# A change to a kernel

A Trainium2 kernel in Tile for eight cores. Each change is traced through the code before it is run; then its result is given, and at the end why.

## The inputs

From the reference program:

~~~python
D_MODEL = 2048
BATCH = 1
SEQ = 1024
DEPTH = 2
CHUNK = 64
WINDOW = 128
WINDOW_CHUNKS = WINDOW // CHUNK
HEAD_DIM = 64
N_Q_HEADS = 16
N_KV_HEADS = 2
Q_PER_KV = N_Q_HEADS // N_KV_HEADS
D_ATTN = N_Q_HEADS * HEAD_DIM
D_KV = N_KV_HEADS * HEAD_DIM
D_RNN = 1024
N_RNN_BLOCKS = 16
RNN_BLOCK = D_RNN // N_RNN_BLOCKS
D_MIX = D_ATTN + D_RNN
D_IN = D_ATTN + 2 * D_KV + D_ATTN + D_RNN + D_RNN
CONV_WIDTH = 4
LRU_C = 8.0
ROPE_THETA = 10000.0
EPS = 1e-6
NEG_INF = -1e30
kernel_name = "hymba_swa_sink_rglru_hybrid"
_drawn_inputs = setup_float32
def setup_float32(seed: int = 0) -> dict:
    key = jax.random.key(0)
    ks = jax.random.split(key, 16)
    f32 = jnp.float32
    x = jax.random.normal(ks[0], (BATCH, SEQ, D_MODEL), f32)
    norm_gain = 1.0 + 0.01 * jax.random.normal(ks[1], (DEPTH, D_MODEL), f32)
    w_in = jax.random.normal(ks[2], (DEPTH, D_MODEL, D_IN), f32) * D_MODEL ** -0.5
    conv_w = jax.random.normal(ks[3], (DEPTH, CONV_WIDTH, D_RNN), f32) * CONV_WIDTH ** -0.5
    conv_b = 0.01 * jax.random.normal(ks[4], (DEPTH, D_RNN), f32)
    w_rgate = jax.random.normal(ks[5], (DEPTH, N_RNN_BLOCKS, RNN_BLOCK, RNN_BLOCK), f32) * RNN_BLOCK ** -0.5
    b_rgate = 0.01 * jax.random.normal(ks[6], (DEPTH, D_RNN), f32)
    w_igate = jax.random.normal(ks[7], (DEPTH, N_RNN_BLOCKS, RNN_BLOCK, RNN_BLOCK), f32) * RNN_BLOCK ** -0.5
    b_igate = 0.01 * jax.random.normal(ks[8], (DEPTH, D_RNN), f32)
    a_c = jax.random.uniform(ks[9], (DEPTH, D_RNN), f32, minval=0.9, maxval=0.999)
    a0 = a_c ** (1.0 / LRU_C)
    lru_param = jnp.log(a0) - jnp.log1p(-a0)
    sinks = jax.random.normal(ks[10], (DEPTH, N_Q_HEADS), f32)
    w_out = jax.random.normal(ks[11], (DEPTH, D_MIX, D_MODEL), f32) * D_MIX ** -0.5
    final_gain = 1.0 + 0.01 * jax.random.normal(ks[12], (D_MODEL,), f32)
    return {"x": x, "norm_gain": norm_gain, "w_in": w_in, "conv_w": conv_w, "conv_b": conv_b,
            "w_rgate": w_rgate, "b_rgate": b_rgate, "w_igate": w_igate, "b_igate": b_igate,
            "lru_param": lru_param, "sinks": sinks, "w_out": w_out, "final_gain": final_gain}
def setup_float32(seed=0):
    import zlib
    import numpy as np
    out = dict(_drawn_inputs(seed))
    spreads = {}
    factors = {'norm_gain': 8.0,
     'b_rgate': 8.0,
     'b_igate': 8.0,
     'sinks': 8.0,
     'final_gain': 33.621,
     'conv_b': 3.488}
    for name, (base, spread) in spreads.items():
        noise = np.random.default_rng([zlib.crc32(name.encode()), seed]).standard_normal(out[name].shape)
        drawn = base * np.exp(spread * noise) if base else spread * noise
        out[name] = __import__('jax').numpy.asarray(drawn.astype(out[name].dtype))
    for name, factor in factors.items():
        out[name] = (out[name] * factor).astype(out[name].dtype)
    return out
def setup_inputs():
    return {k: jnp.asarray(v).astype(jnp.bfloat16) for k, v in setup_float32(0).items()}
~~~

## The kernel

This version passes the check below. Parts that the changes do not touch are left out, as marked.

~~~python
from contextlib import ExitStack
import ml_dtypes
import numpy as np
from concourse import bass, mybir
from concourse.libnrt import (
    PhysicalAddress,
    get_dma_mask_from_physical,
    logical_to_physical_core_id,
)
from concourse.kernels.custom_comms.operand import DstId, remote_transfer
F32 = mybir.dt.float32
F16 = mybir.dt.float16
BF16 = mybir.dt.bfloat16
AF = mybir.ActivationFunctionType
OP = mybir.AluOpType
AX = mybir.AxisListType
POOL = mybir.EngineType.Pool
PE = mybir.EngineType.PE
DVE = mybir.EngineType.DVE
ACT = mybir.EngineType.Activation
NK = 16
TOK = 256
HALO = 64
EXT = TOK + HALO
SC = 64.0
EPS = 1e-6
def input_shard_spec():
    return {
        "conv_w": (None, None, "hbm"),
        "conv_b": (None, "hbm"),
        "w_rgate": (None, "hbm", None, None),
        "b_rgate": (None, "hbm"),
        "w_igate": (None, "hbm", None, None),
        "b_igate": (None, "hbm"),
        "lru_param": (None, "hbm"),
        "sinks": (None, "hbm"),
        "final_gain": ("hbm",),
    }
# ... lines 39 to 64 left out
def _targets(arm):
    me = arm.logical % 128
    rank = me % 8
    par = arm.node_id_4 & 1
    src = logical_to_physical_core_id(me, par, trn_type="TRN2")
    def to(r):
        dst = logical_to_physical_core_id(me - rank + r, par, trn_type="TRN2")
        pa = PhysicalAddress.from_phys(dst, node_id=arm.node_id_4)
        return DstId(rid=pa.rid, pnc=pa.pnc), get_dma_mask_from_physical(src, dst)
    return rank, to
def kernel(tc, ins, outs):
# ... lines 76 to 89 left out
    with ExitStack() as es:
        cst = es.enter_context(tc.sbuf_pool(name="cst", bufs=1))
# ... lines 92 to 95 left out
        def bank(shape=(512,), dt=F32):
            return psp.tile([128, *shape], dt, name="pb", tag="pb")
        def pair():
            return bank((2, TOK))
        cbuf = [act.tile([128, 8, 8], F32, name=f"cbuf{l}") for l in range(2)]
        rp = [act.tile([128, 4, TOK], F16, name=f"rp{c}") for c in range(4)]
        rh = [
            [act.tile([128, 4, HALO], F16, name=f"rh{c}_{s}") for s in range(2)]
            for c in range(4)
        ]
        rmix = [act.tile([128, 4, TOK], F16, name=f"rmix{i}") for i in range(2)]
        ssb = [act.tile([128, 8, 2], F32, name=f"ssb{t}") for t in range(2)]
# ... lines 108 to 111 left out
        identb = cst.tile([128, 128], BF16, name="identb")
        nc.scalar.dma_start(out=identb[:], in_=eye_d[:, :])
        prowl = cst.tile([8, 128], BF16, name="prowl")
        nc.scalar.dma_start(out=prowl[:], in_=ins["lru_param"].rearrange("l (t p) -> (l t) p", p=128))
        prow1 = cst.tile([32, 128], BF16, name="prow1")
        nc.scalar.dma_start(out=prow1[:], in_=ins["norm_gain"].rearrange("l (t p) -> (l t) p", p=128))
        flags = cst.tile([128, 8], F32, name="flags")
# ... lines 119 to 121 left out
        xs = [act.tile([128, 2048], BF16, name=f"xs{i}", tag="big", bufs=3) for i in range(3)]
        xrows = x.rearrange("b s d -> (b s) d")
        halo_off = ((g_s + 3) % 4) * 256 + 192
        def load_x(cs):
            nc.sync.dma_start(out=xs[0][0:64, cs], in_=xrows[bass.ds(halo_off, 64), cs])
            nc.sync.dma_start(out=xs[1][:, cs], in_=xrows[bass.ds(g_s * 256, 128), cs])
            nc.sync.dma_start(out=xs[2][:, cs], in_=xrows[bass.ds(g_s * 256 + 128, 128), cs])
        load_x(slice(0, 512))
        prow2 = cst.tile([56, 128], BF16, name="prow2")
        nc.gpsimd.dma_start(out=prow2[0:32, :], in_=ins["conv_w"].rearrange("l k (t p) -> (l k t) p", p=128))
        for i, nm in enumerate(("conv_b", "b_rgate", "b_igate")):
            nc.gpsimd.dma_start(
                out=prow2[32 + 8 * i : 40 + 8 * i, :], in_=ins[nm].rearrange("l (t p) -> (l t) p", p=128)
            )
        def wslot(shape):
            return wp.tile([128, *shape], BF16, name="w8", tag="w8", bufs=8)
        def load_xr(l):
            src = w_in[l].rearrange("(k p) e -> p k e", p=128)
            step = 2 - l
            ts = []
            for h in range(2):
                t = wslot((8, 512))
                for k in range(0, 8, step):
                    if l == 0 and h == 0 and k in (2, 4):
                        load_x(slice(512, 1024) if k == 2 else slice(1024, 2048))
                    nc.sync.dma_start(
                        out=t[:, k : k + step, :],
                        in_=src[:, 8 * h + k : 8 * h + k + step, bass.ds(f_s * 512 + 2304, 512)],
                    )
                ts.append(t)
            return ts
        def load_cols(l, col):
            src = w_in[l].rearrange("(k p) e -> p k e", p=128)
            step = 8 if l == 0 else 2
            ts = []
            for h in range(2):
                t = wslot((16, 256))
                for k in range(0, 16, step):
                    nc.sync.dma_start(
                        out=t[:, k : k + step, :],
                        in_=src[:, k : k + step, bass.ds(f_s * 512 + col + 256 * h, 256)],
                    )
                ts.append(t)
            return ts
        def load_kv(l):
            src = w_in[l].rearrange("(k p) e -> p k e", p=128)
            t = wp.tile([128, NK, 2, 64], BF16, name="wkv", tag="wkv")
            for a in range(2):
                nc.sync.dma_start(out=t[:, :, a, :], in_=src[:, :, bass.ds(f_s * 64 + 1024 + 128 * a, 64)])
            return t.rearrange("p k a c -> p k (a c)")
        mats = cst.tile([128, 512], F16, name="mats")
        rotm, p1m, p2m, ident = (mats[:, i * 128 : (i + 1) * 128] for i in range(4))
        onesb = cst.tile([128, 512], BF16, name="onesb")
        nc.vector.memset(onesb[:], 1.0)
        gw = []
        for nm in ("w_rgate", "w_igate"):
            t = cst.tile([128, 8, 128], BF16, name=nm + "_sb")
            nc.vector.memset(t[:], 0.0)
            gw.append(t)
        ones32 = cst.tile([128, 128], F32, name="ones32")
        nc.vector.memset(ones32[:], 1.0)
        nhalf = cst.tile([128, 4], F32, name="nhalf")
        nc.vector.memset(nhalf[:], -0.5)
        epsb = cst.tile([128, 1], F32, name="epsb")
        nc.vector.memset(epsb[:], EPS / (SC * SC))
        ss = cst.tile([128, 4], F32, name="ss")
        nc.vector.memset(ss[:], 1.0)
        ssh = cst.tile([128, 2, 2], F32, name="ssh")
        nc.vector.memset(ssh[:], 1.0)
        for b in ssb:
            nc.vector.memset(b[:], 1.0)
        for b in cbuf:
            nc.vector.memset(b[:], 0.0)
            nc.vector.memset(b[:, 1:4, 0:4], 1.0)
        sinkb = cst.tile([128, 2, 4], BF16, name="sinkb")
        fgain = cst.tile([128, 1024], BF16, name="fgain")
        def load_small():
            nc.sync.dma_start(out=mats[:], in_=mats_d[:, :])
            for t, nm in zip(gw, ("w_rgate", "w_igate")):
                for h in range(2):
                    src = ins[nm].rearrange("l (t h) i j -> h i (l t) j", h=2)[h]
                    nc.sync.dma_start(out=t[h * 64 : (h + 1) * 64, :, h * 64 : (h + 1) * 64], in_=src)
            for h in range(2):
                src = ins["sinks"].rearrange("l (p h) -> h l p", h=2)[h]
                nc.sync.dma_start(out=sinkb[h * 64 : (h + 1) * 64, :, :], in_=src.partition_broadcast(64))
        W = []
        cosT = cst.tile([128, EXT], F32, name="cosT")
        sinT = cst.tile([128, EXT], F32, name="sinT")
        mask32 = tmp.tile([128, 128], F32, name="mask32", tag="part")
        for l in range(2):
            d = {}
            d["xr"] = load_xr(l)
            d["kv"] = load_kv(l)
            if l == 0:
                nc.sync.dma_start(out=cosT[:], in_=cos_d[:, bass.ds(g_s * 256, EXT)])
                nc.sync.dma_start(out=sinT[:], in_=sin_d[:, bass.ds(g_s * 256, EXT)])
                load_small()
                nc.sync.dma_start(
                    out=mask32[:], in_=mask_d.rearrange("r p c -> (r p) c")[bass.ds(sp_pid * 128, 128), :]
                )
            d["q"] = load_cols(l, 0)
            if l == 1:
                nc.sync.dma_start(out=fgain[:], in_=ins["final_gain"][:].partition_broadcast(128))
            d["ga"] = load_cols(l, 1280)
            d["gr"] = load_cols(l, 3328)
            d["o"] = []
            if l == 0:
                for c in range(4):
                    t = wslot((8, 512))
                    for part in range(4):
                        row = f_s * 512 + 1024 * (part // 2) + 256 * (part % 2)
                        src = w_out[0, bass.ds(row, 256), c * 512 : c * 512 + 512]
                        nc.sync.dma_start(
                            out=t[:, 2 * part : 2 * part + 2, :], in_=src.rearrange("(k p) e -> p k e", p=128)
                        )
                    d["o"].append(t)
            else:
                for off in (f_s * 512, f_s * (-512) + 512, f_s * 512 + 1024, f_s * (-512) + 1536):
                    t = wslot((4, 1024))
                    src = w_out[1, bass.ds(off, 512), bass.ds(f_s * 1024, 1024)].rearrange("(k p) e -> p k e", p=128)
                    for part in range(4):
                        nc.sync.dma_start(out=t[:, part, :], in_=src[:, part, :])
                    d["o"].append(t)
            W.append(d)
        NSEM = 8
# ... lines 247 to 249 left out
        ) as cc:
            sems = list(cc.sems)
            def xfer(dst_id, mask, sem, src, dst):
                return remote_transfer(
                    dst_ids=[dst_id], dma_engine_mask=mask, remote_sem=sem.sem, src=src, dst=dst
                )
            def send_carry(l, cown):
# ... lines 257 to 272 left out
            def send_part(c, part, ph):
# ... lines 274 to 285 left out
                cc.wait_inc(sem, 16, acquire=[rp[c][:], rh[c][0][:], rh[c][1][:]])
            def send_partner(sem, src, dst):
                for arm in tc.SwitchCoreId([POOL], n=512):
                    rank, to = _targets(arm)
                    did, legal = to(rank ^ 1)
                    assert legal == 0xFFFF
                    cc.remote_dma_fused([xfer(did, legal, sem, src[:], dst[:])])
                cc.wait_inc(sem, 16, acquire=[dst[:]])
# ... lines 294 to 302 left out
            par = cst.tile([128, 96], F32, name="par")
# ... lines 304 to 306 left out
            gs = cst.tile([128, 16], F32, name="gs")
            nc.vector.tensor_scalar(out=gs[:], in0=gain[:, 0:16], scalar1=1.0 / SC, scalar2=None, op0=OP.mult)
            spa = cst.tile([128, 8], F32, name="spa")
# ... lines 310 to 312 left out
            hT = act.tile([128, NK, EXT], F16, name="hT0", tag="hT")
            xT = act.tile([128, NK, TOK], BF16, name="xT")
            def halo_mask(cs):
                nc.vector.tensor_scalar(
                    out=xs[0][0:64, cs], in0=xs[0][0:64, cs], scalar1=flags[0:64, 0:1], scalar2=None, op0=OP.mult
                )
            halo_mask(slice(0, 512))
            def transposes(k2):
                ps = bank((1024,), BF16)
                pv = ps[:, 0 : 2 * EXT].rearrange("p (a t) -> p a t", a=2)
                for j in range(2):
                    cs = slice((k2 + j) * 128, (k2 + j + 1) * 128)
                    nc.tensor.transpose(pv[:, j, 0:64], xs[0][0:64, cs], identb[0:64, 0:64])
                    nc.tensor.transpose(pv[:, j, 64:192], xs[1][:, cs], identb[:])
                    nc.tensor.transpose(pv[:, j, 192:320], xs[2][:, cs], identb[:])
                for j in range(2):
                    k = k2 + j
                    nc.scalar.activation(out=hT[:, k, :], in_=pv[:, j, :], func=AF.Copy, scale=gs[:, k : k + 1])
                nc.vector.tensor_copy(out=xT[:, k2 : k2 + 2, :], in_=pv[:, :, 64:320])
            def rstd_cols(ssum, c):
                ms = tmp.tile([128, 4], F32, name="ms", tag="ms")
                nc.vector.tensor_scalar(
                    out=ms[:, 0:3], in0=ssum, scalar1=c, scalar2=EPS / (SC * SC), op0=OP.mult, op1=OP.add,
                )
                rs = tmp.tile([128, 4], F32, name="rs", tag="rs")
                nc.gpsimd.tensor_tensor(out=rs[:, 0:3], in0=ms[:, 0:3], in1=nhalf[:, 0:3], op=OP.pow)
                dgs = []
                for i in range(3):
                    dg = tmp.tile([128, 128], F32, name="dg", tag="dg", bufs=3)
# ... lines 342 to 346 left out
            def rstd_rows(dgs):
                ps = bank()
                for dg, n, o in zip(dgs, (64, 128, 128), (0, 64, 192)):
                    nc.tensor.matmul(ps[:, o : o + n], lhsT=ones32[0:n, :], rhs=dg[0:n, 0:n], start=True, stop=True)
                rr16 = act.tile([128, EXT], F16, name="rr16", tag="rr16")
                nc.vector.tensor_copy(out=rr16[:], in_=ps[:, 0:EXT])
                return rr16, ps
            def rope_tables(ps):
                cosr = act.tile([128, EXT], F32, name="cosr", tag="cosr")
                sinr = act.tile([128, EXT], F32, name="sinr", tag="sinr")
                nc.vector.tensor_tensor(out=sinr[:], in0=ps[:, 0:EXT], in1=sinT[:], op=OP.mult)
                nc.vector.tensor_tensor(out=cosr[:], in0=ps[:, 0:EXT], in1=cosT[:], op=OP.mult)
                return cosr, sinr
            def sqrt_table():
                warm = tmp.tile([128, 4], F32, name="warm", tag="warm")
                nc.scalar.activation(out=warm[:], in_=ones32[:, 0:4], func=AF.Sqrt)
            def tanh_table():
                warm = tmp.tile([128, 4], F32, name="warm", tag="warm")
                nc.scalar.activation(out=warm[:], in_=nhalf[:], func=AF.Tanh)
            def xr_mm(xps, w, k):
                for m in range(4):
                    nc.tensor.matmul(
                        xps[m][:, 0:260], lhsT=w["xr"][k // 8][:, k % 8, m * 128 : (m + 1) * 128],
                        rhs=hT[:, k, 60:320], start=(k == 0), stop=(k == NK - 1),
                    )
            def kv_mm(kvps, wkv, k):
                nc.tensor.matmul(
                    kvps[:, 0:EXT], lhsT=wkv[:, k, :], rhs=hT[:, k, :], start=(k == 0), stop=(k == NK - 1)
                )
            def sinks_and_mask():
                sink = cst.tile([128, 2, 4], F32, name="sink")
                nsink = cst.tile([128, 2, 4], F32, name="nsink")
                nc.vector.tensor_copy(out=sink[:], in_=sinkb[:])
                nc.vector.tensor_scalar(out=nsink[:], in0=sink[:], scalar1=-1.0, scalar2=None, op0=OP.mult)
                maskb = cst.tile([128, 128], BF16, name="maskb")
                nc.vector.tensor_copy(out=maskb[:], in_=mask32[:])
                return sink, nsink, maskb
            def conv_params():
                pp2 = bank((56,), BF16)
                nc.tensor.transpose(pp2[:], prow2[:], identb[0:56, 0:56])
                nc.vector.tensor_copy(out=par[:, 32:88], in_=pp2[:])
            def diag_part(t, l, lo, hi, eng):
                for i in range(lo, hi):
                    eng.tensor_scalar(
                        out=t[:, i, :], in0=identb[:], scalar1=par[:, 32 + l * 16 + i : 33 + l * 16 + i],
                        scalar2=1.0 / 128.0, op0=OP.mult, op1=OP.mult,
                    )
            def gate_params():
                bh = cst.tile([128, 16], F32, name="bh")
                nc.vector.tensor_scalar(out=bh[:], in0=par[:, 72:88], scalar1=0.5, scalar2=None, op0=OP.mult)
                pl = par[:, 88:96]
                spm = cst.tile([128, 8], F32, name="spm")
                nc.vector.tensor_scalar(out=spm[:], in0=pl, scalar1=-1.0, scalar2=0.0, op0=OP.mult, op1=OP.max)
                sp4 = cst.tile([128, 8], F32, name="sp4")
                nc.vector.tensor_tensor(out=sp4[:], in0=spm[:], in1=spa[:], op=OP.add)
                nsp4 = cst.tile([128, 8], F32, name="nsp4")
                nc.vector.tensor_scalar(out=nsp4[:], in0=sp4[:], scalar1=-4.0, scalar2=None, op0=OP.mult)
                nc.vector.tensor_scalar(out=sp4[:], in0=sp4[:], scalar1=4.0, scalar2=None, op0=OP.mult)
                gf1 = cst.tile([128, 16], F32, name="gf1")
# ... lines 406 to 408 left out
                cbs = cst.tile([128, 8], F32, name="cbs")
                nc.vector.tensor_scalar(out=cbs[:], in0=par[:, 64:72], scalar1=1.0 / 128.0, scalar2=None, op0=OP.mult)
                return bh, sp4, nsp4, gf1, cbs
            for l in range(2):
                w = W[l]
                kv = act.tile([128, EXT], F16, name="kv", tag="kv")
                xraw = tmp.tile([128, 4, 260], F16, name="xraw", tag="xraw", bufs=1)
                xr16 = tmp.tile([128, 4, 260], F16, name="xr16", tag="xr16", bufs=1)
                def xr_copy():
                    for m in range(4):
                        nc.scalar.activation(out=xraw[:, m, :], in_=xps[m][:, 0:260], func=AF.Copy)
                def kv_copy():
                    nc.scalar.activation(out=kv[:], in_=kvps[:, 0:EXT], func=AF.Copy)
                def scale_xr():
                    for m in range(4):
                        nc.vector.tensor_tensor(out=xr16[:, m, :], in0=xraw[:, m, :], in1=rr16[:, 60:320], op=OP.mult)
                def q_copy(ps):
                    q16 = tmp.tile([128, 2, TOK], F16, name="q16", tag="q16")
                    nc.scalar.activation(out=q16[:], in_=ps[:], func=AF.Copy)
                    return q16
                if l == 0:
                    diag = cst.tile([128, 16, 128], BF16, name="diag0", tag="diag")
                    transposes(0)
                    transposes(2)
                    halo_mask(slice(512, 1024))
                    xps = [bank() for _ in range(4)]
                    def sq_half(j, h):
                        i, n = (0, 64) if j == 0 else (2, 128)
                        cs = slice(1024 * h, 1024 * h + 1024)
                        junk = act.tile([128, 1024], BF16, name="junk", tag="jk")
                        nc.vector.scalar_tensor_tensor(
                            out=junk[0:n], in0=xs[i][0:n, cs], scalar=1.0, in1=xs[i][0:n, cs],
                            op0=OP.mult, op1=OP.mult, accum_out=ssh[0:n, h, j : j + 1],
                        )
                    for k in range(0, NK, 2):
# ... lines 444 to 450 left out
                        if k == 4:
                            junk = act.tile([128, 2048], BF16, name="junk2", tag="x2s")
                            nc.scalar.activation(out=junk[:], in_=xs[1][:], func=AF.Square, accum_out=ss[:, 1:2])
                        if k == 8:
                            nc.vector.tensor_tensor(out=ss[:, 0:3:2], in0=ssh[:, 0, :], in1=ssh[:, 1, :], op=OP.add)
                            dgs = rstd_cols(ss[:, 0:3], 1.0 / (2048.0 * SC * SC))
                            bh, sp4, nsp4, gf1, cbs = gate_params()
                        xr_mm(xps, w, k)
                        xr_mm(xps, w, k + 1)
                        if k == 0:
                            transposes(4)
                            halo_mask(slice(1024, 2048))
                    xr_copy()
                    tanh_table()
                    rr16, rps = rstd_rows(dgs)
                    scale_xr()
                    kvps = bank()
                    for k in range(NK):
                        kv_mm(kvps, w["kv"], k)
                    kv_copy()
                    cosr, sinr = rope_tables(rps)
                else:
                    xps = [bank() for _ in range(4)]
                    kvps = bank()
                    qa = pair()
                    def qa_mm(ks):
                        for j in range(2):
                            for k in ks:
                                nc.tensor.matmul(
                                    qa[:, j, :], lhsT=w["q"][0][:, k, j * 128 : (j + 1) * 128],
                                    rhs=hT[:, k, 64:320], start=(j == 0 and k == 0), stop=(j == 1 and k == NK - 1),
                                )
# ... lines 483 to 488 left out
                    for k in range(12, NK):
                        xr_mm(xps, w, k)
                    sps = bank()
                    for k in range(4):
                        nc.tensor.matmul(
                            sps[:, 0:EXT], lhsT=onesb[:, 0:128], rhs=sq[0][:, k, :], start=(k == 0), stop=(k == 3)
                        )
                    rt = tmp.tile([128, EXT], F32, name="rt", tag="t2")
                    nc.scalar.activation(
                        out=rt[:], in_=sps[:, 0:EXT], func=AF.Sqrt, scale=1.0 / 2048.0, bias=epsb[:, 0:1]
                    )
                    xr_copy()
# ... lines 501 to 506 left out
                    rr16 = act.tile([128, EXT], F16, name="rr16", tag="rr16")
                    nc.vector.reciprocal(out=rt[:], in_=rt[:])
                    nc.vector.tensor_copy(out=rr16[:], in_=rt[:])
                    scale_xr()
                    cosr = act.tile([128, EXT], F32, name="cosr", tag="cosr")
                    sinr = act.tile([128, EXT], F32, name="sinr", tag="sinr")
                    nc.vector.tensor_tensor(out=sinr[:], in0=sinT[:], in1=rt[:], op=OP.mult)
                    nc.vector.tensor_tensor(out=cosr[:], in0=cosT[:], in1=rt[:], op=OP.mult)
                    x2_sel(3, x2h)
                qT = act.tile([128, 4, TOK], F16, name="qT", tag="qT")
                def rope_1(q16):
                    cb = cosr[:, 64:320].unsqueeze(1).to_broadcast([128, 2, TOK])
                    t1 = tmp.tile([128, 2, TOK], F32, name="t1", tag="t1")
                    nc.gpsimd.tensor_tensor(out=t1[:], in0=q16[:], in1=cb, op=OP.mult)
                    return t1
                def rope_2(q16):
                    rps = pair()
                    nc.tensor.matmul(rps[:], lhsT=rotm, rhs=q16[:], start=True, stop=True)
                    sb = sinr[:, 64:320].unsqueeze(1).to_broadcast([128, 2, TOK])
                    t2 = tmp.tile([128, 2, TOK], F32, name="t2", tag="t2")
                    nc.vector.tensor_tensor(out=t2[:], in0=rps[:], in1=sb, op=OP.mult)
                    return t2
                def q_add(t1, t2, h):
                    nc.vector.tensor_tensor(out=qT[:, 2 * h : 2 * h + 2, :], in0=t1[:], in1=t2[:], op=OP.add)
                xc = act.tile([128, 4, TOK], F16, name="xc", tag="xc")
                def conv(h):
                    ps = pair()
                    for j in range(2):
                        m = 2 * h + j
                        for kk in range(4):
                            nc.tensor.matmul(
                                ps[:, j, :], lhsT=diag[:, kk * 4 + m, :], rhs=xr16[:, m, kk + 1 : kk + 257],
                                start=(kk == 0), stop=(kk == 3),
                            )
                    for j in range(2):
                        m = 2 * h + j
                        nc.scalar.activation(
                            out=xc[:, m, :], in_=ps[:, j, :], func=AF.Identity,
                            bias=cbs[:, l * 4 + m : l * 4 + m + 1],
                        )
                sT = tmp.tile([128, 4], F32, name="sT", tag="sT")
                a_t = act.tile([128, 4, TOK], F32, name="a_t", tag="big", bufs=3)
                yv = act.tile([128, 4, TOK], F32, name="yv", tag="big", bufs=3)
                v1 = act.tile([128, 4, TOK], F16, name="v1", tag="big", bufs=3)
                mu = act.tile([128, 4, TOK], F16, name="mu", tag="hf")
                def lru_gate(m):
                    gp = pair()
                    j = l * 4 + m
                    nc.tensor.matmul(gp[:, 0, :], lhsT=gw[0][:, j, :], rhs=xc[:, m, :], start=True, stop=True)
                    nc.tensor.matmul(gp[:, 1, :], lhsT=gw[1][:, j, :], rhs=xc[:, m, :], start=True, stop=True)
                    tr_ = gp[:, 0, :]
                    ti_ = tmp.tile([128, TOK], F32, name="ti_", tag="ti_")
                    nc.scalar.activation(
                        out=tr_, in_=tr_, func=AF.Tanh, scale=64.0, bias=bh[:, j : j + 1],
                        accum_out=sT[:, m : m + 1],
                    )
                    nc.scalar.activation(
                        out=ti_[:], in_=gp[:, 1, :], func=AF.Tanh, scale=64.0, bias=bh[:, 8 + j : 9 + j]
                    )
                    nc.scalar.activation(
                        out=a_t[:, m, :], in_=tr_, func=AF.Exp, scale=nsp4[:, j : j + 1], bias=nsp4[:, j : j + 1]
                    )
                    th = tmp.tile([128, TOK], F32, name="th", tag="th", bufs=3)
                    nc.scalar.activation(
                        out=th[:], in_=tr_, func=AF.Tanh, scale=sp4[:, j : j + 1], bias=sp4[:, j : j + 1]
                    )
                    a2 = tmp.tile([128, TOK], F32, name="a2", tag="a2")
                    nc.gpsimd.tensor_tensor(out=a2[:], in0=a_t[:, m, :], in1=a_t[:, m, :], op=OP.mult)
                    nc.vector.scalar_tensor_tensor(
                        out=v1[:, m, :], in0=ti_[:], scalar=1.0, in1=xc[:, m, :], op0=OP.add, op1=OP.mult
                    )
                    return a2, th
                def lru_y(m, a2, th):
                    nc.vector.scalar_tensor_tensor(
                        out=yv[:, m, :], in0=a2[:], scalar=1.0, in1=th[:], op0=OP.add, op1=OP.mult
                    )
                u = v1
                def lru_sqrt():
                    for h in range(2):
                        hs = slice(2 * h, 2 * h + 2)
                        nc.scalar.activation(out=mu[:, hs, :], in_=yv[:, hs, :], func=AF.Sqrt, scale=0.25)
                cown = act.tile([128, 8], F32, name="cown", tag="cown", bufs=2)
                def local_scan(h):
                    hs = slice(2 * h, 2 * h + 2)
                    nc.vector.tensor_tensor(out=u[:, hs, :], in0=v1[:, hs, :], in1=mu[:, hs, :], op=OP.mult)
                    hl = tmp.tile([128, 2, TOK], F16, name="hl", tag="hl", bufs=1)
                    for j in range(2):
                        m = 2 * h + j
                        nc.vector.tensor_tensor_scan(
                            out=hl[:, j, :], data0=a_t[:, m, :], data1=u[:, m, :], initial=0.0,
                            op0=OP.mult, op1=OP.add,
                        )
                    nc.vector.tensor_copy(out=cown[:, 4 + 2 * h : 6 + 2 * h], in_=hl[:, :, TOK - 1])
                def carry_decay():
                    sTt = tmp.tile([128, 4], F32, name="sTt", tag="sTt")
                    nc.vector.tensor_scalar(out=sTt[:], in0=sT[:], scalar1=float(TOK), scalar2=None, op0=OP.add)
                    nc.vector.tensor_tensor(out=sTt[:], in0=sTt[:], in1=nsp4[:, l * 4 : l * 4 + 4], op=OP.mult)
                    nc.scalar.activation(out=cown[:, 0:4], in_=sTt[:], func=AF.Exp, bias=flags[:, 3:4])
                kT = act.tile([128, EXT], F16, name="kT", tag="kT")
                vt = act.tile([128, 4, 64], F16, name="vt", tag="vt")
                def k_rope():
                    kps1, kps2 = bank(), bank()
                    nc.tensor.matmul(kps1[:, 0:EXT], lhsT=p1m, rhs=kv[:], start=True, stop=True)
                    nc.tensor.matmul(kps2[:, 0:EXT], lhsT=p2m, rhs=kv[:], start=True, stop=True)
                    k1 = tmp.tile([128, EXT], F32, name="k1", tag="t1")
                    k2_ = tmp.tile([128, EXT], F32, name="k2", tag="t2")
                    nc.vector.tensor_tensor(out=k1[:], in0=kps1[:, 0:EXT], in1=cosr[:], op=OP.mult)
                    nc.vector.tensor_tensor(out=k2_[:], in0=kps2[:, 0:EXT], in1=sinr[:], op=OP.mult)
                    nc.vector.tensor_tensor(out=kT[:], in0=k1[:], in1=k2_[:], op=OP.add)
                    nc.vector.tensor_tensor(out=kv[64:128, :], in0=kv[64:128, :], in1=rr16[64:128, :], op=OP.mult)
                def v_tr():
                    vps = bank((4, 64), F16)
                    for c in range(4):
                        nc.tensor.transpose(
                            vps[:, c, :], kv[64:128, c * 64 : c * 64 + 128], mats[64:128, 448:512]
                        )
                    nc.vector.tensor_copy(out=vt[:], in_=vps[:])
                mixA = act.tile([128, 4, TOK], F16, name="mixA", tag="mixA")
                mixR = act.tile([128, 4, TOK], F16, name="mixR", tag="mixR")
                sga = act.tile([128, 4, TOK], F16, name="sga", tag="sga")
                sgr = act.tile([128, 4, TOK], F16, name="sgr", tag="sgr")
                def gate_mm(ts, m, ps, ks=range(NK)):
                    for k in ks:
                        nc.tensor.matmul(
                            ps[:, m % 2, :], lhsT=ts[m // 2][:, k, (m % 2) * 128 : (m % 2) * 128 + 128],
                            rhs=hT[:, k, 64:320], start=(k == 0), stop=(k == NK - 1),
                        )
                def silu_c(ps, via_act):
                    rrb = rr16[:, 64:320].unsqueeze(1).to_broadcast([128, 2, TOK])
                    gg = tmp.tile([128, 2, TOK], F16, name="gg", tag="gg")
                    if via_act is None:
                        nc.vector.tensor_tensor(out=gg[:], in0=ps[:], in1=rrb, op=OP.mult)
                    else:
                        gr_ = tmp.tile([128, 2, TOK], F16, name="gr_", tag="gr_")
                        nc.scalar.activation(out=gr_[:], in_=ps[:], func=AF.Copy)
                        via_act.tensor_tensor(out=gg[:], in0=gr_[:], in1=rrb, op=OP.mult)
                    return gg
                def silu_t(gg):
                    gt = tmp.tile([128, 2, TOK], F16, name="gt", tag="gt")
                    nc.scalar.activation(out=gt[:], in_=gg[:], func=AF.Tanh, scale=0.5)
                    return gt
                def silu_b(gt, gg, sg, h):
                    nc.vector.scalar_tensor_tensor(
                        out=sg[:, 2 * h : 2 * h + 2, :], in0=gt[:], scalar=1.0, in1=gg[:], op0=OP.add, op1=OP.mult
                    )
                P_ = {}
                Pn_ = {}
                PT_ = {}
                def logits(pr, prev=None):
                    Ss = []
                    mx = tmp.tile([128, 2, 4], F32, name="mx", tag="mx")
                    for i in range(2):
                        c = 2 * pr + i
                        S = bank((4, 128))
                        for p in range(4):
                            for h in range(2):
                                hs = slice(h * 64, h * 64 + 64)
                                if c == 0:
                                    nc.tensor.matmul(
                                        S[hs, p, :], lhsT=onesb[hs, 0:64], rhs=maskb[hs, :], start=True, stop=False
                                    )
                                nc.tensor.matmul(
                                    S[hs, p, :], lhsT=qT[hs, p, c * 64 : c * 64 + 64],
                                    rhs=kT[hs, c * 64 : c * 64 + 128], start=(c != 0), stop=True,
                                )
                        nc.vector.tensor_reduce(out=mx[:, i, :], in_=S[:], op=OP.max, axis=AX.X)
                        Ss.append(S)
                    if prev is not None:
                        probs_den(prev)
                    ng = tmp.tile([128, 2, 4], F32, name="ng", tag="ng")
                    nc.vector.scalar_tensor_tensor(
                        out=ng[:], in0=mx[:], scalar=-0.125,
                        in1=nsink[:, l, :].unsqueeze(1).to_broadcast([128, 2, 4]), op0=OP.mult, op1=OP.min,
                    )
                    es_ = tmp.tile([128, 2, 4], F32, name="es_", tag="es_")
                    nc.vector.tensor_tensor(
                        out=es_[:], in0=ng[:], in1=sink[:, l, :].unsqueeze(1).to_broadcast([128, 2, 4]), op=OP.add
                    )
                    den = tmp.tile([128, 2, 4], F32, name="den", tag="den")
                    nc.scalar.activation(out=es_[:], in_=es_[:], func=AF.Exp)
                    Ps = []
                    for i in range(2):
                        P = tmp.tile([128, 4, 128], F16, name="P", tag="P", bufs=4)
                        for p in range(4):
                            nc.scalar.activation(
                                out=P[:, p, :], in_=Ss[i][:, p, :], func=AF.Exp, scale=0.125,
                                bias=ng[:, i, p : p + 1], accum_out=den[:, i, p : p + 1],
                            )
                        Ps.append(P)
                    P_[pr] = Ps, den, es_
                def probs_den(pr):
                    Ps, den, es_ = P_[pr]
                    nc.vector.tensor_tensor(out=den[:], in0=den[:], in1=es_[:], op=OP.add)
                    rd = tmp.tile([128, 2, 4], F32, name="rd", tag="rd")
                    nc.vector.reciprocal(out=rd[:], in_=den[:])
                    P_[pr] = Ps, rd
                def probs(c):
                    Ps, rd = P_[c // 2]
                    Pn = tmp.tile([128, 4, 128], F16, name="Pn", tag="Pn", bufs=3)
# ... lines 706 to 717 left out
                def p_tr(c):
                    PTp = bank((4, 128), F16)
                    for p in range(4):
                        nc.tensor.transpose(PTp[:, p, :], Pn_[c][:, p, :], ident)
                    PT = tmp.tile([128, 4, 128], F16, name="PT", tag="PT")
                    nc.vector.tensor_copy(out=PT[:], in_=PTp[:])
                    PT_[c] = PT
                O_ = {}
                def pv_mm(c):
                    O = bank((4, 64))
                    for h in range(2):
                        nc.tensor.matmul(
                            O[h * 64 : h * 64 + 64], lhsT=vt[:, c, :], rhs=PT_[c][:, :, h * 64 : h * 64 + 64],
                            start=True, stop=True,
                        )
                    O_[c] = O
                def pv_out(c):
                    O = O_[c]
                    nc.vector.scalar_tensor_tensor(
                        out=mixA[:, :, c * 64 : c * 64 + 64], in0=O[:], scalar=1.0 / 128.0,
                        in1=sga[:, :, c * 64 : c * 64 + 64], op0=OP.mult, op1=OP.mult,
                    )
                def carry_states():
                    ah = tmp.tile([128, 2, 4, 3], F32, name="ah", tag="ah")
# ... lines 742 to 745 left out
                    hcs = tmp.tile([128, 12], F32, name="hcs", tag="hcs")
                    hf = act.tile([128, 4, TOK], F16, name="hf", tag="hf")
                    nc.vector.tensor_tensor_scan(
                        out=hcs[:], data0=ah[:, 0].rearrange("p m j -> p (m j)"),
                        data1=ah[:, 1].rearrange("p m j -> p (m j)"), initial=0.0, op0=OP.mult, op1=OP.add,
                    )
                    return hf, hcs
                def local_states(m):
                    nc.vector.tensor_tensor_scan(
                        out=hf[:, m, :], data0=a_t[:, m, :], data1=u[:, m, :], initial=hcs[:, 3 * m + 2 : 3 * m + 3],
                        op0=OP.mult, op1=OP.add,
                    )
                if l == 0:
# ... lines 759 to 762 left out
                    y1 = lru_gate(1)
                    sink, nsink, maskb = sinks_and_mask()
                    qa = pair()
                    gate_mm(w["q"], 0, qa)
# ... lines 767 to 882 left out
                if l == 0:
                    hT = act.tile([128, NK, EXT], F16, name="hT1", tag="hT")
                    x2s = act.tile([128, 8, TOK], F16, name="x2s", tag="x2s")
                    sq = []
                    def o_mm(ps, c, j, ks):
                        for jj in range(2):
                            m = 4 * c + j + jj
                            for k in ks:
                                src = mixA if k < 4 else mixR
                                nc.tensor.matmul(
                                    ps[:, jj, :], lhsT=w["o"][c][:, k, (j + jj) * 128 : (j + jj) * 128 + 128],
                                    rhs=src[:, k % 4, :], start=(k == 0 and jj == 0), stop=(k == 7 and jj == 1),
                                )
                    def o_chunk(c, ks=range(8), ps=None):
                        ps = ps or [pair(), pair()]
                        for b in range(2):
                            o_mm(ps[b], c, 2 * b, ks)
                        return ps
                    def o_send(c, ps):
                        part = tmp.tile([128, 4, TOK], F16, name="part", tag="part")
                        for b in range(2):
                            m = 4 * c + 2 * b
                            nc.vector.scalar_tensor_tensor(
                                out=part[:, 2 * b : 2 * b + 2, :], in0=xT[:, m : m + 2, :], scalar=0.5 / SC,
                                in1=ps[b][:], op0=OP.mult, op1=OP.add,
                            )
                        ph = tmp.tile([128, 4, HALO], F16, name="ph", tag="ph")
                        nc.scalar.activation(out=ph[:], in_=part[:, :, 192:256], func=AF.Copy)
                        send_part(c, part, ph)
                        return part
                    def x2_chunk(c, part):
                        x2h = tmp.tile([128, 4, EXT], F16, name="x2h", tag="x2h")
# ... lines 915 to 933 left out
                    def x2_rest(c, x2h):
                        s = act.tile(
                            [128, 4, EXT], BF16, name=f"sq{c}", tag="big" if c < 3 else "jk", bufs=3 if c < 3 else 1
                        )
                        nc.scalar.activation(out=s[:], in_=x2h[:], func=AF.Square)
                        sq.append(s)
                    def sq_add(i, j):
                        nc.vector.tensor_tensor(out=sq[i][:], in0=sq[i][:], in1=sq[j][:], op=OP.add)
                    def x2_sel(c, x2h):
                        o = 4 * (c % 2)
                        if c < 2:
                            nc.vector.tensor_scalar(
                                out=x2s[:, o : o + 4, :], in0=x2h[:, :, 64:320], scalar1=flags[:, 1:2],
                                scalar2=None, op0=OP.mult,
                            )
                        else:
                            nc.vector.scalar_tensor_tensor(
                                out=x2s[:, o : o + 4, :], in0=x2h[:, :, 64:320], scalar=flags[:, 2:3],
                                in1=x2s[:, o : o + 4, :], op0=OP.mult, op1=OP.add,
                            )
                    diag = cst.tile([128, 16, 128], BF16, name="diag1", tag="diag")
# ... lines 955 to 965 left out
                    hold = tmp.tile([1, 1], BF16, name="hold", tag="hold")
# ... lines 967 to 976 left out
                    def f_resid(t):
                        for n in range(2):
                            for j in range(4):
                                nc.tensor.matmul(
                                    yps[t][n][:, j * 128 : (j + 1) * 128],
                                    lhsT=x2s[:, 4 * n + j, t * 128 : (t + 1) * 128], rhs=ident,
                                    start=(j == 0), stop=False,
                                )
                    def f_mm(t, n, bs):
                        for b in bs:
                            for k in range(4):
                                nc.tensor.matmul(
                                    yps[t][n][:], lhsT=lhs[b][:, k, t * 128 : (t + 1) * 128],
                                    rhs=w["o"][b][:, k, n * 512 : (n + 1) * 512],
                                    start=False, stop=(b == 3 and k == 3),
                                )
# ... lines 993 to 997 left out
        fo = [act.tile([128, 2], F32, name=f"fo{t}") for t in range(2)]
        yg = [act.tile([128, 1024], F16, name=f"yg{t}", tag=("sga", "sgr")[t]) for t in range(2)]
        dummy = [act.tile([128, 3, 4], F32, name=f"dummy{t}") for t in range(2)]
        ybuf = [[wp.tile([128, 4, 1024], F16, name="yb", tag="w8", bufs=8) for _ in range(2)] for _ in range(2)]
# ... lines 1002 to 1004 left out
        ) as cc:
# ... lines 1006 to 1041 left out
            def piece(t, n):
                jk = tmp.tile([128, 512], BF16, name="jk", tag="ti_")
                nc.scalar.activation(out=jk[:], in_=yps[t][n][:], func=AF.Square, accum_out=fo[t][:, n : n + 1])
                if n == 1:
                    ship(t, None)
                cs = slice(512 * n, 512 * n + 512)
                nc.vector.tensor_tensor(out=yg[t][:, cs], in0=yps[t][n][:], in1=fgain[:, cs], op=OP.mult)
                ship(t, n)
            def rstd(t):
                nc.vector.tensor_copy(out=ssb[t][:, 0, :], in_=fo[t][:])
                fr = tmp.tile([128, 4], F32, name="fr", tag="fr")
                nc.vector.tensor_reduce(
                    out=fr[:], in_=ssb[t].rearrange("p (g f) n -> p g (f n)", f=2), op=OP.add, axis=AX.X
                )
                fq = tmp.tile([128, 4], F32, name="fq", tag="fq")
                nc.scalar.activation(out=fq[:], in_=fr[:], func=AF.Sqrt, scale=1.0 / 2048.0, bias=epsb[:, 0:1])
                nc.vector.reciprocal(out=fq[:], in_=fq[:])
                return fq
            yo2 = act.tile([128, 2, 2048], BF16, name="yo2", tag="hT")
            def yo(t, g):
                if t == 0 and g < 2:
                    return yo2[:, g, :]
                if t == 1 and g == 1:
                    return act.tile([128, 2048], BF16, name="yo", tag="x2s")[:]
                return act.tile([128, 2048], BF16, name="yo", tag="big", bufs=3)[:]
# ... lines 1067 to 1107 left out
            for t in range(2):
                cc.wait_inc(done[t], 24, acquire_for_writing=[yg[t][:], fo[t][:]], block_collective=True)
~~~

## The check

Each version is built for the chip and then run in the instruction-level simulator with its race detector on. The run must end, and the outputs must be finite and agree with the reference within bounds. A version can fail by a data race, a semaphore race, a deadlock, NaN or inf, wrong values, a read of memory that it has not written, or a refusal by the build. The simulator fills memory that was never written with NaN and refuses most reads of bytes that still belong to an earlier tile. Tile gives a tile its slot at its first write; tiles of one tag take their slots in the order in which the code first writes them, while other ready work may be reordered; a deadlock over slots is found when the kernel is built. The race detector takes semaphore waits and drains, with what follows from them, as order. Queue order serves between TensorE's matmuls and transposes, except in the row-tile case below; on another engine it does not order a compute instruction's write after an earlier compute instruction's read, whatever the distance. It also counts as data races, when nothing orders them, two engines on one PSUM bank and 32-partition quadrant, reads included; two matmuls from different row tiles of one tiling mode into one bank and quadrant; and two Pool instructions in which different Q7 cores both read or both write the same 16 partitions, the cores being counted from each operand's start partition. A wait on an engine's compute instruction covers its earlier compute instructions. Most reads of SBUF or PSUM bytes last written under another tensor's name are refused, padding included.

## Change 1, to the kernel above

~~~diff
--- before.py
+++ after.py
@@ -193,7 +193,7 @@
         for b in cbuf:
             nc.vector.memset(b[:], 0.0)
             nc.vector.memset(b[:, 1:4, 0:4], 1.0)
-        sinkb = cst.tile([128, 2, 4], BF16, name="sinkb")
+        sinkb = cst.tile([128, 2, 8], BF16, name="sinkb")
         fgain = cst.tile([128, 1024], BF16, name="fgain")
         def load_small():
             nc.sync.dma_start(out=mats[:], in_=mats_d[:, :])
@@ -201,9 +201,7 @@
                 for h in range(2):
                     src = ins[nm].rearrange("l (t h) i j -> h i (l t) j", h=2)[h]
                     nc.sync.dma_start(out=t[h * 64 : (h + 1) * 64, :, h * 64 : (h + 1) * 64], in_=src)
-            for h in range(2):
-                src = ins["sinks"].rearrange("l (p h) -> h l p", h=2)[h]
-                nc.sync.dma_start(out=sinkb[h * 64 : (h + 1) * 64, :, :], in_=src.partition_broadcast(64))
+            nc.sync.dma_start(out=sinkb[:], in_=ins["sinks"][:, :].partition_broadcast(128))
         W = []
         cosT = cst.tile([128, EXT], F32, name="cosT")
         sinT = cst.tile([128, EXT], F32, name="sinT")
@@ -376,7 +374,12 @@
             def sinks_and_mask():
                 sink = cst.tile([128, 2, 4], F32, name="sink")
                 nsink = cst.tile([128, 2, 4], F32, name="nsink")
-                nc.vector.tensor_copy(out=sink[:], in_=sinkb[:])
+                heads = sinkb.rearrange("p l (u v h) -> v p l h u", u=2, v=2)
+                for v in range(2):
+                    vs = slice(64 * v, 64 * v + 64)
+                    nc.vector.tensor_copy(
+                        out=sink.rearrange("p l (h u) -> p l h u", h=2)[vs], in_=heads[v][vs]
+                    )
                 nc.vector.tensor_scalar(out=nsink[:], in0=sink[:], scalar1=-1.0, scalar2=None, op0=OP.mult)
                 maskb = cst.tile([128, 128], BF16, name="maskb")
                 nc.vector.tensor_copy(out=maskb[:], in_=mask32[:])
@@ -428,9 +431,9 @@
                     return q16
                 if l == 0:
                     diag = cst.tile([128, 16, 128], BF16, name="diag0", tag="diag")
+                    halo_mask(slice(512, 1024))
                     transposes(0)
                     transposes(2)
-                    halo_mask(slice(512, 1024))
                     xps = [bank() for _ in range(4)]
                     def sq_half(j, h):
                         i, n = (0, 64) if j == 0 else (2, 128)
@@ -513,7 +516,7 @@
                     nc.vector.tensor_tensor(out=sinr[:], in0=sinT[:], in1=rt[:], op=OP.mult)
                     nc.vector.tensor_tensor(out=cosr[:], in0=cosT[:], in1=rt[:], op=OP.mult)
                     x2_sel(3, x2h)
-                qT = act.tile([128, 4, TOK], F16, name="qT", tag="qT")
+                qT = act.tile([128, 2, 4, 2, 64], F16, name="qT", tag="qT")
                 def rope_1(q16):
                     cb = cosr[:, 64:320].unsqueeze(1).to_broadcast([128, 2, TOK])
                     t1 = tmp.tile([128, 2, TOK], F32, name="t1", tag="t1")
@@ -527,7 +530,11 @@
                     nc.vector.tensor_tensor(out=t2[:], in0=rps[:], in1=sb, op=OP.mult)
                     return t2
                 def q_add(t1, t2, h):
-                    nc.vector.tensor_tensor(out=qT[:, 2 * h : 2 * h + 2, :], in0=t1[:], in1=t2[:], op=OP.add)
+                    nc.vector.tensor_tensor(
+                        out=qT[:, h].rearrange("p c v t -> p v c t"),
+                        in0=t1.rearrange("p v (c t) -> p v c t", c=4), in1=t2.rearrange("p v (c t) -> p v c t", c=4),
+                        op=OP.add,
+                    )
                 xc = act.tile([128, 4, TOK], F16, name="xc", tag="xc")
                 def conv(h):
                     ps = pair()
@@ -658,15 +665,16 @@
                     for i in range(2):
                         c = 2 * pr + i
                         S = bank((4, 128))
-                        for p in range(4):
-                            for h in range(2):
-                                hs = slice(h * 64, h * 64 + 64)
+                        for h in range(2):
+                            hs = slice(h * 64, h * 64 + 64)
+                            for u in range(2):
                                 if c == 0:
                                     nc.tensor.matmul(
-                                        S[hs, p, :], lhsT=onesb[hs, 0:64], rhs=maskb[hs, :], start=True, stop=False
+                                        S[:, 2 * h + u, :], lhsT=onesb[hs, 0:128], rhs=maskb[hs, :],
+                                        start=True, stop=False,
                                     )
                                 nc.tensor.matmul(
-                                    S[hs, p, :], lhsT=qT[hs, p, c * 64 : c * 64 + 64],
+                                    S[:, 2 * h + u, :], lhsT=qT[hs, u, c].rearrange("p v t -> p (v t)"),
                                     rhs=kT[hs, c * 64 : c * 64 + 128], start=(c != 0), stop=True,
                                 )
                         nc.vector.tensor_reduce(out=mx[:, i, :], in_=S[:], op=OP.max, axis=AX.X)
@@ -727,7 +735,7 @@
                     O = bank((4, 64))
                     for h in range(2):
                         nc.tensor.matmul(
-                            O[h * 64 : h * 64 + 64], lhsT=vt[:, c, :], rhs=PT_[c][:, :, h * 64 : h * 64 + 64],
+                            O[h * 64 : h * 64 + 64], lhsT=vt[:, c, :], rhs=PT_[c][:, 2 * h : 2 * h + 2, :],
                             start=True, stop=True,
                         )
                     O_[c] = O
~~~

### Trace

1. Hunks in order.
 - `sinkb` grows from `[128, 2, 4]` to `[128, 2, 8]` BF16 (16 to 32 bytes per partition).
 - `load_small`: two strided broadcast DMAs become one, `ins["sinks"][:, :].partition_broadcast(128)`.
 - `sinks_and_mask`: one copy becomes two, one per partition half v, with heads permuted.
 - `halo_mask(slice(512, 1024))` moves ahead of `transposes(0)` and `transposes(2)`.
 - `qT` changes from `[128, 4, TOK]` to `[128, 2, 4, 2, 64]`, the same 1024 elements.
 - `q_add` writes `qT[:, h]` through a permuted pattern.
 - `logits`: the output becomes `S[:, 2 * h + u, :]`, and lhsT is `[64, 128]`; tag "pb".
 - `pv_mm`: rhs becomes `PT_[c][:, 2 * h : 2 * h + 2, :]`.

2. Sinks load. `sinks` is sharded on its second dim. The old `"l (p h) -> h l p"` with h=2 filled 4 columns, so the core holds 8 heads. The new source is `[2, 8]` broadcast to `[128, 2, 8]`, equal to the tile. All 32 bytes in every partition are written by one DMA before the copy reads them under the same name. Every-byte coverage closes the unwritten-read question.

3. Sinks permutation. `"p l (u v h) -> v p l h u"` splits head number = 4u + 2v + h. The old meaning was head = 2p + h, so p = 2u + v. The destination column is (h u) = 2h + u on partitions 64v to 64v+63. First trip v=0: columns 0..3 receive heads 0, 4, 1, 5. Last trip v=1: heads 2, 6, 3, 7 on partitions 64..127. Both copies read and write the same partition half, and each side has three free dims (2, 2, 2). Together they cover all of `sink`, which `nsink` then reads. Whether these numbers suit the new S layout is checked in step 6.

4. Halo mask move. The mask touches `xs[0][0:64, 512:1024]`. `transposes(0)` reads columns 0..255 and `transposes(2)` reads 256..511, which the earlier `halo_mask(slice(0, 512))` covers. `transposes(4)` needs 512..767 and still comes later. The moved op now makes VectorE wait for `load_x(slice(512, 1024))` before the `xT` copies. That load sits on the sync queue between the first `w8` chunks of `load_xr(0)`. Could it depend on those transposes? Its destination is a first-use slot and the eight-deep `w8` ring is at its first tile, so it waits on nothing later. Only timing moves.

5. `qT` layout. `q_add(t1, t2, h)` has t1 `[128, 2, 256]`: the two m-blocks 2h and 2h+1, so v is the block within the pair and the argument h is u. `t1.rearrange("p v (c t) -> p v c t", c=4)` is `[128, 2, 4, 64]`. The output `qT[:, h]` is `[128, c=4, v=2, t=64]` viewed as p v c t. Element (u, c, v, t) therefore holds pair 2u+v, token 64c+t. Three free dims per operand fit the 3-D patterns of a two-tensor VectorE op. Sizes and values agree, so the layout is right provided each reader uses it.

6. `logits` values. `qT[hs, u, c].rearrange("p v t -> p (v t)")` is `[64, 128]`, contiguous. Its output partition is 64v+t, with 128 keys in `S[:, 2h + u, :]`. Partition half v, column 2h+u is head 4u+2v+h, exactly the sink placement of step 3. For c=0 the mask rows `maskb[hs, :]` are summed by `onesb[hs, 0:128]`: K=64 as before, now M=128. `onesb` is 512 wide and set by memset. Arithmetic is consistent here.

7. `logits` array placement. Old code: for h=0, lhsT on partitions 0..63 and output `S[0:64, p, :]`; for h=1, partitions 64..127 and output `S[64:128, p, :]`. The row tiles were 0 and 64, and they wrote quadrants {0,1} and {2,3}: disjoint. New code:
 - h=0, u=0 and u=1: row tile 0, K=64, M=128, output on all four quadrants, columns 0..127 and 128..255 of the bank of S.
 - h=1, u=0 and u=1: row tile 64, K=64, M=128, the same four quadrants, columns 256..383 and 384..511 of the same bank.

 `S = bank((4, 128))` is 512 fp32 = 2048 bytes, exactly one bank. So two row tiles of one tiling mode (64 rows by 128 columns) write one bank and all its quadrants. Does anything order the h=0, u=1 product before the h=1, u=0 product? The operands `qT`, `kT`, `onesb` and `maskb` were ready before the loop, so they force no wait between the two. The Trainium skill's PSUM page says that different row tiles may not access one bank at the same time, that software must synchronise them, and that such writes raise the collision error at four or more columns per matmul. Here each has 128.

8. Could TensorE queue order save it? The TensorE page lets MATMULs from different row groups run concurrently, starting about 4 ns apart. Tile adds no wait between two TensorE instructions that write one bank of one tile, and the check excepts row tiles from queue order. Disjoint columns do not help, since the hazard is per bank and quadrant. Middle trip c=1 has no mask products but the same four QK products, with the same clash; c=3 likewise. The suspicion stands: an unordered PSUM bank conflict in every chunk of both layers.

9. Other mixed-height products for comparison. `transposes` uses only row tile 0 for its 64-row piece, and its others span 128 rows. `rstd_rows` does the same. `v_tr` uses only rows 64..127. None of these pairs two row tiles in one bank.

10. `pv_mm`. PT[c] is [keys, column 2h+u, 64v+t]. The slice 2h..2h+1 gives `[128, 2, 128]` in order u, v, t, which flattens to p = 2u+v, then t, matching `O[h*64:...]` as `[64, 4, 64]`: 256 elements each. The shapes differ in split (2×128 against 4×64); whether the builder objects is not shown by the printed lines. K is 128 and the column tiles are 0 and 64, so there is no row-tile issue. `probs` and the callers are partly left out; its per-column scaling by `rd` would fit the new columns.

11. Weighing. Values, sizes and coverage line up across the changed places. The split shape in `pv_mm` is a small uncertain build risk. The certain fault is step 7: row tiles 0 and 64 both writing all quadrants of one S bank with nothing between them. The forecast is a data race reported on the `logits` matmuls, first at c=0 in layer 0.

Verdict before the run: it fails with a data race (chance of passing: 4 in 100).

### Result

The version failed with a data race.

~~~text
concourse.bass_interp.WorkerRaceCondition: Worker process crashed during simulation: 1 (exit code 1), 2 (exit code 1), 3 (exit code 1), 4 (exit code 1), 5 (exit code 1), 6 (exit code 1), 7 (exit code 1), 8 (exit code 1)
Worker 1 raised bass_rust.PsumBankConflict: PSUM bank conflict (core 0): PE WRITE(pb_838) and the earlier PE WRITE(pb_838) both use PSUM bank 1, partitions 0-31, and nothing orders them: the earlier instruction is PE instruction #515 and engine PE is only synchronized with PE instructions through #491. PSUM collision: two Tensor Engine matmuls from different row tiles (stationary operands at SBUF partitions 0 and 64, tiling mode 64x128) write the same PSUM bank quadrant (partitions 0-127 and 0-127) without ordering. The PE array runs different row tiles of one tiling mode concurrently; on trn2 [cut]
Prior Instruction I-842 :  PE Matmult out=[dt.float32@pb_838_set+128:[[512, 128], [1, 128]]] in=[dt.float16@kT_627_set:[[320, 64], [1, 128]], dt.float16@qT_619_set+512:[[1024, 64], [1, 128]]] start_tensor_calc=False stop_tensor_calc=True tile_size=(64, 128) tile_position=(0, 0) ldweights=False  layer=timed_kernel
Current Instruction I-843 :  PE Matmult out=[dt.float32@pb_838_set+256:[[512, 128], [1, 128]]] in=[dt.bfloat16@maskb_694_set+8192:[[128, 64], [1, 128]], dt.bfloat16@onesb_151_set+32768:[[512, 64], [1, 128]]] start_tensor_calc=True stop_tensor_calc=False tile_size=(64, 128) tile_position=(64, 0) ldweights=False  layer=timed_kernel
Prior Instruction Traceback:
File "kernel.py", line 825, in kernel
logits(0)
File "kernel.py", line 676, in logits
nc.tensor.matmul(
~~~

## Trying a fix

Step 7 found it: I-842 (`kT`, `qT`, tile_position (0, 0)) and I-843 (`maskb`, `onesb`, tile_position (64, 0)) both write `pb_838`, bank 1. The repair must give each row tile its own bank; grouping by `h` instead of by chunk does so with two banks still.

~~~diff
--- before.py
+++ after.py
@@ -663,20 +663,23 @@
                     Ss = []
                     mx = tmp.tile([128, 2, 4], F32, name="mx", tag="mx")
-                    for i in range(2):
-                        c = 2 * pr + i
+                    for h in range(2):
+                        hs = slice(h * 64, h * 64 + 64)
                         S = bank((4, 128))
-                        for h in range(2):
-                            hs = slice(h * 64, h * 64 + 64)
+                        for i in range(2):
+                            c = 2 * pr + i
                             for u in range(2):
                                 if c == 0:
                                     nc.tensor.matmul(
-                                        S[:, 2 * h + u, :], lhsT=onesb[hs, 0:128], rhs=maskb[hs, :],
+                                        S[:, 2 * i + u, :], lhsT=onesb[hs, 0:128], rhs=maskb[hs, :],
                                         start=True, stop=False,
                                     )
                                 nc.tensor.matmul(
-                                    S[:, 2 * h + u, :], lhsT=qT[hs, u, c].rearrange("p v t -> p (v t)"),
+                                    S[:, 2 * i + u, :], lhsT=qT[hs, u, c].rearrange("p v t -> p (v t)"),
                                     rhs=kT[hs, c * 64 : c * 64 + 128], start=(c != 0), stop=True,
                                 )
-                        nc.vector.tensor_reduce(out=mx[:, i, :], in_=S[:], op=OP.max, axis=AX.X)
+                        nc.vector.tensor_reduce(
+                            out=mx[:, :, 2 * h : 2 * h + 2], in_=S.rearrange("p (i u) k -> p i u k", i=2),
+                            op=OP.max, axis=AX.X,
+                        )
                         Ss.append(S)
                     if prev is not None:
@@ -698,5 +701,5 @@
                         for p in range(4):
                             nc.scalar.activation(
-                                out=P[:, p, :], in_=Ss[i][:, p, :], func=AF.Exp, scale=0.125,
+                                out=P[:, p, :], in_=Ss[p // 2][:, 2 * i + p % 2, :], func=AF.Exp, scale=0.125,
                                 bias=ng[:, i, p : p + 1], accum_out=den[:, i, p : p + 1],
                             )
~~~

Each `S` now takes products from one row tile only, in queue order, so the conflict closes. Still two banks per `logits` call, though both now stay live until the second chunk's `Exp`. The reduce takes a four-dimensional view and writes a strided `mx`. Mask and product stay adjacent, so accumulation holds. Remaining risks are slot order in the left-out callers and wrong values that the race hid; both look small. Chance of passing: 87 in 100.

The patched version passed the check.

The run bears out the cause. The patch cures the fault: each bank takes products from one row tile, with no wait added. "The repair must give each row tile its own bank" is too strong, since a wait or separate quadrants would also do. It gives up the first bank's release after chunk 2 * pr's `Exp`, and no part of the change. The patched version was not run on a chip.

## Why change 1 failed

The deciding rule is in the message and in the Trainium skill's PSUM page: different row tiles of one tiling mode must not write one bank and quadrant unordered, and disjoint columns do not help. In the kernel before the change, `S[hs, p, :]` put row tile 0 on partitions 0..63 and row tile 64 on 64..127, so the quadrants differed. The hazard is real on the chip too: error 1004 at four or more columns.

The trace in hindsight. The forecast was right. Step 7 decided it, with step 8 refusing queue order as an excuse. Step 8's count holds: c=1 has the same four QK products without the mask products. Step 7 asks about "the h=1, u=0 product"; at c=0 the reported one is its mask product, whose operands `onesb` and `maskb` the step also counts. Step 10's doubt about `[128, 2, 128]` against `[64, 4, 64]` is settled: the run got past the build, and the patched version keeps that line. Step 4's reorder also stands in the patched version. Step 10 claimed only a likely fit for `probs`, which is partly left out; the patched version passed with it unchanged.

To carry over. When a change moves or widens the outputs of matmuls from different row tiles of one tiling mode, check whether two row tiles now write one PSUM bank and quadrant. If they do, give them separate banks or quadrants, or put a wait between them; disjoint columns of one bank do not separate them.
